# A change to a kernel

A Trainium2 kernel in Tile. Each change is traced through the code before it is run; then its result is given, and at the end why.

## The inputs

From the reference program:

~~~python
D_MODEL = 1024
BATCH = 1
SEQ = 512
DEPTH = 1
N_META = 16
BLOCK_Q = 128
DIFF_HEADS = 8
DIFF_HEAD_DIM = 64
DIFF_V_DIM = 2 * DIFF_HEAD_DIM
DIFF_QK = DIFF_HEADS * 2 * DIFF_HEAD_DIM
DIFF_WIDTH = DIFF_HEADS * DIFF_V_DIM
SB_HEADS = 16
SB_HEAD_DIM = 64
SB_WIDTH = SB_HEADS * SB_HEAD_DIM
IN_SIZES = [DIFF_QK, DIFF_QK, DIFF_WIDTH, DIFF_WIDTH,
            SB_WIDTH, SB_WIDTH, SB_WIDTH, SB_WIDTH,
            D_MODEL, D_MODEL]
IN_OFFSETS = [int(v) for v in np.cumsum(IN_SIZES)[:-1]]
N_IN = int(sum(IN_SIZES))
DN_ALPHA = (2.0 * DEPTH) ** 0.25
DN_BETA = (8.0 * DEPTH) ** -0.25
LN_EPS = 1e-5
RMS_EPS = 1e-5
kernel_name = 'hybrid_diffattn_stickbreaking_gated_merge'
_drawn_inputs = setup_inputs
def setup_inputs(seed: int = 0) -> dict:
    key = jax.random.key(seed)
    ks = jax.random.split(key, 14)
    f32 = jnp.float32
    x = jax.random.normal(ks[0], (BATCH, SEQ, D_MODEL), f32)
    meta_tokens = jax.random.normal(ks[1], (N_META, D_MODEL), f32)
    emb_ln_g = 1.0 + 0.02 * jax.random.normal(ks[2], (D_MODEL,), f32)
    emb_ln_b = 0.02 * jax.random.normal(ks[3], (D_MODEL,), f32)
    col_scale = np.concatenate([np.full((n,), DN_BETA if i in (2, 6) else 1.0, np.float32)
                                for i, n in enumerate(IN_SIZES)])
    w_in = jax.random.normal(ks[4], (DEPTH, D_MODEL, N_IN), f32) * (D_MODEL ** -0.5) * jnp.asarray(col_scale)
    b_gate = 0.01 * jax.random.normal(ks[5], (DEPTH, 2, D_MODEL), f32)
    diff_lambda = 0.1 * jax.random.normal(ks[6], (DEPTH, 4, DIFF_HEAD_DIM), f32)
    diff_subln_g = 1.0 + 0.02 * jax.random.normal(ks[7], (DEPTH, DIFF_V_DIM), f32)
    w_br_diff = jax.random.normal(ks[8], (DEPTH, DIFF_WIDTH, D_MODEL), f32) * (DIFF_WIDTH ** -0.5) * DN_BETA
    w_br_sb = jax.random.normal(ks[9], (DEPTH, SB_WIDTH, D_MODEL), f32) * (SB_WIDTH ** -0.5) * DN_BETA
    w_out = jax.random.normal(ks[10], (DEPTH, D_MODEL, D_MODEL), f32) * (D_MODEL ** -0.5) * DN_BETA
    ln_g = 1.0 + 0.02 * jax.random.normal(ks[11], (DEPTH, D_MODEL), f32)
    ln_b = 0.02 * jax.random.normal(ks[12], (DEPTH, D_MODEL), f32)
    return {'x': x, 'meta_tokens': meta_tokens, 'emb_ln_g': emb_ln_g, 'emb_ln_b': emb_ln_b,
            'w_in': w_in, 'b_gate': b_gate, 'diff_lambda': diff_lambda, 'diff_subln_g': diff_subln_g,
            'w_br_diff': w_br_diff, 'w_br_sb': w_br_sb, 'w_out': w_out, 'ln_g': ln_g, 'ln_b': ln_b}
def setup_inputs(seed=0):
    import zlib
    import numpy as np
    out = dict(_drawn_inputs(seed))
    spreads = {}
    factors = {'meta_tokens': 4.293,
     'emb_ln_g': 2.765,
     'emb_ln_b': 2.734,
     'b_gate': 34.679,
     'diff_lambda': 5.519,
     'diff_subln_g': 34.807,
     'ln_g': 7.984,
     'ln_b': 8.168}
    for name, (base, spread) in spreads.items():
        noise = np.random.default_rng([zlib.crc32(name.encode()), seed]).standard_normal(out[name].shape)
        drawn = base * np.exp(spread * noise) if base else spread * noise
        out[name] = __import__('jax').numpy.asarray(drawn.astype(out[name].dtype))
    for name, factor in factors.items():
        out[name] = (out[name] * factor).astype(out[name].dtype)
    return out
~~~

## The kernel

This version passes the check below. Parts that the changes do not touch are left out, as marked.

~~~python
from contextlib import ExitStack
import concourse.bass as bass
import concourse.tile as tile
from concourse import mybir
from concourse.bass import ds, ts
from concourse.masks import make_identity
from concourse._compat import with_exitstack
F32 = mybir.dt.float32
F32R = mybir.dt.float32r
BF16 = mybir.dt.bfloat16
AF = mybir.ActivationFunctionType
ALU = mybir.AluOpType
PSUM = bass.MemoryType.PSUM
P = 128
D = 1024
KT = D // P
S = 512
M = 16
L = M + S
NB = S // P
H2 = L // 2
EPS = 1e-5
LAM_INIT = 0.8 - 0.6
DN_ALPHA = 2.0 ** 0.25
NKEY = [M + P * (i + 1) for i in range(NB)]
AOFF = [0, 256, 640, 1152]
AW = 1792
ZOFF = [0, 144, 416, 816]
ZW = 1344
# ... lines 30 to 37 stand in the diff
def hybrid_block_kernel(ctx: ExitStack, tc: tile.TileContext, x, meta, emb_g, emb_b, w_in, b_gate,
                        diff_lambda, subln_g, w_br_d, w_br_s, w_out, ln_g, ln_b, out):
    nc = tc.nc
    v, s, g, pe = nc.vector, nc.scalar, nc.gpsimd, nc.tensor
    w_in = w_in[0].rearrange("(k p) n -> p k n", p=P)
    w_br_d = w_br_d[0].rearrange("(k p) n -> p k n", p=P)
    w_br_s = w_br_s[0].rearrange("(k p) n -> p k n", p=P)
    w_out = w_out[0].rearrange("(k p) n -> p k n", p=P)
    const = ctx.enter_context(tc.tile_pool(name="const", bufs=1))
    hpool = ctx.enter_context(tc.tile_pool(name="hT", bufs=1))
    wpool = ctx.enter_context(tc.tile_pool(name="w", bufs=3))
    ypool = ctx.enter_context(tc.tile_pool(name="y", bufs=1))
    gpool = ctx.enter_context(tc.tile_pool(name="g", bufs=6))
    dram = ctx.enter_context(tc.tile_pool(name="dram", bufs=1, space=bass.MemoryType.DRAM))
    early = ExitStack()
    apool = early.enter_context(tc.tile_pool(name="a", bufs=3))
    pj = ctx.enter_context(tc.tile_pool(name="pj", bufs=3, space=PSUM))
    psc = ctx.enter_context(tc.tile_pool(name="psc", bufs=2, space=PSUM))
    ptp = ctx.enter_context(tc.tile_pool(name="ptp", bufs=2, space=PSUM))
    pav = ctx.enter_context(tc.tile_pool(name="pav", bufs=1, space=PSUM))
    UNITS = [("d", h) for h in range(8)] + [("s", p) for p in range(8)]
    seq = [("qd", 0), ("qd", 1), ("kd", 0), ("vd", 0)]
    for u, (kind, n) in enumerate(UNITS):
        if u + 1 < len(UNITS):
            other, i = UNITS[u + 1]
# ... lines 63 to 70 stand in the diff
    items, names, loads = [], [], []
    for n, (kind, i) in enumerate(seq):
        if kind in ("BD", "BS", "wd", "ws"):
            if kind[0] == "B":
                tiles = [(w_br_d if kind == "BD" else w_br_s)[:, :, ts(2 * i + m, P)] for m in range(2)]
            else:
                tiles = [w_in[:, :, ds(COL[x + kind[1]] + i * P, P)] for x in "kv"]
            (a11, a12), (a21, a22) = [[w[:, ts(k, 4)] for k in range(2)] for w in tiles]
            ring = "rawa" if kind[0] == "B" else "rawk"
            o = len(loads)
            if ring == "rawa":
                loads += [(a11, None, "raw"), (a21, (a11,), ring), (a21, (a22,), ring), (a12, None, "raw"), (a22, None, "raw")]
                items += [o, o + 1, (o + 2, o), o + 3, o + 2, o + 4, (None, o + 3)]
            else:
                loads += [(a11, None, "raw"), (a21, (a11,), ring), (a21, (a22, a11), ring), (a12, None, "raw"),
                          (a21, (a22,), ring), (a22, None, "raw")]
                items += [o, o + 1, o + 2, o + 3, o + 4, o + 5, (o + 2, o + 3)]
        elif n < 4:
            items += [None, None]
        else:
            c = COL[kind] + i * P
            items += [len(loads), len(loads) + 1]
            loads += [(w_in[:, ts(k, 4), c:c + P], None, "raw") for k in range(2)]
        names += [(kind, i)] * (len(items) - len(names))
    for c in range(2):
        loads += [(w_out[:, k, ts(c, 512)], None, "raw") for k in range(KT)]
    WOUT = len(loads) - 2 * KT
    left = [0] * len(loads)
    for item in items:
        for l in item if isinstance(item, tuple) else [item]:
            if l is not None:
                left[l] += 1
    for l in range(WOUT, len(loads)):
        left[l] = 1
    raw0 = ypool.tile([P, 4, KT, P], F32, tag="ys", name="raw0")
    raws, second, split, sums, later = {}, {}, [], {}, []
    rings = {"raw": (6, []), "rawk": (5, []), "rawa": (4, [])}
    sum_loads, other_loads = [[l for l, x in enumerate(loads) if (x[2] == "rawk") == y] for y in (True, False)]
    state = {"h": 0, "n": 0, "ahead": 4}
    pools = {"raw": wpool}
    def first_load(n):
        kind, i = seq[n]
        nc.sync.dma_start(raw0[:, n], w_in[:, :, ds(COL[kind] + i * P, P)])
    def fetch(most=99):
        for order in (sum_loads, other_loads):
            while order and most:
# ... lines 117 to 123 left out
                if more is not None:
# ... lines 125 to 127 left out
                    else:
                        for n in range(len(more)):
                            later.append((state["n"] + 3 + 3 * n, lambda l=l: added(l)))
                        later.sort(key=lambda x: x[0])
                raws[l] = raw
                log.append(order.pop(0))
                most -= 1
    def added(l):
        if second.get(l):
            placed(second[l].pop(0), ORDERED[3:])
# ... lines 138 to 148 left out
    def hi(h):
        assert len(split) == h
        item = items[h]
        assert not second.get(item)
        raw = raw0[:, h // 2, ts(h % 2, 4)] if item is None else sums.pop(h) if isinstance(item, tuple) else raws[item]
        wh, wl = [wpool.tile([P, 4, P], F32R, tag=w, name=w, bufs=6) for w in ("wh", "wl")]
        split.append((raw, wh, wl))
        s.copy(wh, raw)
# ... lines 157 to 171 left out
    def take(kind, i, count=2):
        h = state["h"]
        assert names[h:h + count] == [(kind, i)] * count, (names[h:h + count], kind, i)
# ... lines 175 to 185 left out
    def placed(work, engines=ORDERED):
        ins = nc.cur_bb.bb.instructions
        n = len(ins)
        work()
        for e in engines:
            new = next((i for i in ins[n:] if i.engine == e), None)
            old = next((ins[m] for m in range(n - 1, max(n - 400, 0), -1) if ins[m].engine == e), None)
            if new is not None and old is not None:
                follow(new, old)
    def keep_order(first, engines=ORDERED):
        before = {}
# ... lines 197 to 246 left out
    hTh = hpool.tile([P, KT, 48 + L], F32R, tag="hTh", name="hTh")[:, :, 48:]
    hTl = hpool.tile([P, KT, 48 + L], F32R, tag="hTl", name="hTl")[:, :, 48:]
# ... lines 249 to 269 left out
    def rstd(i, shift=False):
# ... lines 271 to 273 left out
        if shift:
            nmr[i] = rp.tile([P, 1], F32, tag="nmr", name="nmr")
            g.tensor_tensor(nmr[i], mv[:, 0:1], negone, op=ALU.mult)
            g.tensor_tensor(nmr[i], nmr[i], rs, op=ALU.mult)
    def norm_s(i, o):
        s.activation(xns[i][:, o], xts[i][:, o], AF.Identity, scale=xrs[:, i:i + 1], bias=nmr[i])
    def norm_v(i, o):
        v.tensor_scalar(xns[i][:, o], xts[i][:, o], xmv[:, i, 0:1], xrs[:, i:i + 1], op0=ALU.subtract, op1=ALU.mult)
# ... lines 282 to 284 left out
    A0 = [[apool.tile([P, S], F32R, tag=f"A{c}", name=f"A{c}") for c in range(2)] for n in range(2)]
# ... lines 286 to 289 left out
    def q_lo(n):
        for c, own, _ in reversed(HEADS):
            v.scalar_tensor_tensor(A0[n][c][HI], pss[n][own], 0.125, A0[n][0][own].bitcast(F32), op0=ALU.mult,
# ... lines 293 to 299 left out
    def pair_of(name, dtype=F32, n=L):
# ... lines 301 to 307 left out
    def scaled(b, k, eng=s):
# ... lines 309 to 311 left out
        else:
            v.tensor_scalar(o, i, cols[:, k:k + 1], cols[:, 8 + k:9 + k], op0=ALU.mult, op1=ALU.add)
    def query(n, o, w, k):
        pe.matmul(pss[n][:, ds(o, w)], raw0[:, n, k, :], hF[k][:, ds(M + o, w)], start=(k == 0), stop=(k == KT - 1))
    HALF = slice(M, M + 256), slice(M + 256, L)
    def high(half, k, copy):
        copy(hTh[:, k, HALF[half]], hF[k][:, HALF[half]])
# ... lines 319 to 328 left out
    def norm0():
        norm_v(0, X0)
        norm_s(0, X1)
        s.copy(cols[:, :16], av0[:, :16])
    def mnorm():
        v.tensor_scalar(mn, mt, mmv[:, 0:1], mrs, op0=ALU.subtract, op1=ALU.mult)
# ... lines 335 to 340 left out
    def meta():
        o = hM
        tmv = tm[:, :KT * M].rearrange("p (k m) -> p k m", k=KT)
        v.tensor_tensor(o, tmv, cols[:, 0:8].unsqueeze(2).to_broadcast([P, KT, M]), op=ALU.mult)
# ... lines 345 to 352 left out
    def lam0():
        for c in range(2):
            v.tensor_tensor_reduce(lscr, lamb[:, 2 * c, :], lamb[:, 2 * c + 1, :], 1.0, 0.0, ALU.mult, ALU.add,
# ... lines 356 to 360 left out
    steps = dict(a=scaled, d=lambda b, k: scaled(b, k, v), x=lambda b, k: query(0, P * b, P, k),
                 y=lambda h, k: query(1, 256 * h, 256, k), s=lambda h, k: high(h, k, s.copy),
                 h=lambda h, k: high(h, k, v.tensor_copy), l=low, N=norms, S=stat)
    steps["t"] = lambda i, j: turn(i, tps[i // 2], range(2 * j, 2 * j + 2))
    steps["F"] = fill
    steps["H"], steps["L"] = lambda n, c: hi(2 * n + c), lambda n, c: lo(2 * n + c)
    words = dict(lam0=lam0, lam1=lam1, lam2=lam2, hm=lambda: s.copy(hTh[:, :, :M], hM), lm=low_meta, norm0=norm0, mnorm=mnorm, mturn=mturn, meta=meta, more=more_banks,
                 m0=lambda: stats(4, 0), m1=lambda: stats(4, 1), mr=lambda: rstd(4))
    def order(text):
        for step in text.split():
            if step in words:
                words[step]()
            else:
                steps[step[0]](*map(int, step[1:]))
# ... lines 375 to 387 left out
    s.copy(cols[:, 16:33], tm[:, 128:145])
    s.mul(g08, cols[:, 32:33], 1.0 - LAM_INIT)
    start.close()
    def proj_tok(res, kind, i):
        n = take(kind, i)
        ps = pj.tile([P, 512], F32, tag="pj", name="ps")
        for k in range(KT):
            if k % 4 == 0:
                prep(n + k // 4 + state["ahead"])
            _, wh, wl = split[n + k // 4]
            pe.matmul(ps, wh[:, k % 4, :], hTh[:, k, M:], start=(k == 0), stop=False)
            pe.matmul(ps, wh[:, k % 4, :], hTl[:, k, M:], start=False, stop=False)
            pe.matmul(ps, wl[:, k % 4, :], hTh[:, k, M:], start=False, stop=(k == KT - 1))
            if k < KT - 1:
                yield 0.64
        res.append(ps)
    def proj_pos(res, kind, i):
        n = take(kind, i)
        for c in range(2):
            ps = pj.tile([P, 512], F32, tag="pj", name="ps")
            if n > 4:
                prep(n + c + state["ahead"])
            for k in range(KT):
                _, wh, wl = split[n + k // 4]
                for m, (a, b) in enumerate(((wh, hTh), (wh, hTl), (wl, hTh))):
                    pe.matmul(ps[:, :H2], a[:, k % 4, :], b[:, k, ts(c, H2)], start=(k == 0 and m == 0),
                              stop=(k == KT - 1 and m == 2))
                if k < KT - 1:
                    yield 0.33
            res.append(ps)
            if c == 0:
                yield 0.33
    def gate(n, j, y, store=None):
        res = []
        yield from proj_tok(res, "g" + n, j)
        sg = gpool.tile([P, S], F32, tag="sg", name="sg")
        s.activation(sg, res[0], AF.Sigmoid)
        v.tensor_tensor(sg, res[0], sg, op=ALU.mult)
        y = y()
        g.tensor_tensor(y, sg, y, op=ALU.mult)
# ... lines 428 to 433 stand in the diff
        yield from proj_tok(res, "m" + "ds"[c], j)
        if t is None:
            t = gpool.tile([P, S], F32, tag="sg", name=f"sm{c}")
        s.activation(t, res[0], AF.Sigmoid, bias=cols[:, 16 + 8 * c + j:17 + 8 * c + j])
        sm[c, j] = t
        yield 0.64
    def run(proj, steps=()):
        steps, now = sorted(steps, key=lambda x: x[0]), 0.0
        for part in proj:
            for dt in part:
                now += dt
                while steps and steps[0][0] <= now:
                    steps.pop(0)[1]()
        for _, step in steps:
            step()
    with tc.tile_pool(name="att", bufs=1) as ap:
        apads = []
        for n in range(2):
            a = ap.tile([P, AW], F32, name=f"apad{n}")
            for i in range(NB):
                g.memset(a[:, AOFF[i] + NKEY[i]:(AOFF + [AW])[i + 1]], 0.0)
            apads.append(a)
        tails = {}
        v4d = ap.tile([P, P], F32R, name="v4d")
        v4s = ap.tile([P, 4, 64], F32R, name="v4s")
        for n in ("d", 0, 1):
            tails[n] = (v4d if n == "d" else v4s[:, 2 * n:2 * n + 2].rearrange("p c d -> p (c d)"),
                        ap.tile([P, 32], F32R, name=f"a4{n}"))
        for t in (v4d, v4s, *(tails[n][1] for n in tails)):
            g.memset(t.bitcast(F32), 0.0)
        E = [ap.tile([P, ZW], F32, name=f"e{c}") for c in range(2)]
        diag, staged = [], []
        K = [ap.tile([P, 2, L], F32R, name=f"k{c}") for c in range(2)]
        for c in range(2):
            g.memset(K[c][HI, 1, :].bitcast(F32), 0.0)
        def stage_q(unit, kind, n):
            res = []
            yield from proj_tok(res, "q" + kind, n)
            ps = res[0]
            A = [apool.tile([P, S], F32R, tag=f"A{c}", name=f"A{c}") for c in range(2)]
            low = gpool.tile([P, S], F32R, tag="sg", name="low")
            s.activation(A[0], ps, AF.Copy, scale=0.125)
            v.scalar_tensor_tensor(low, ps, 0.125, A[0].bitcast(F32), op0=ALU.mult, op1=ALU.subtract)
            for o, src in ((A[1][LO], A[0][HI]), (A[1][HI], low[HI]), (A[0][HI], low[LO])):
                nc.sync.dma_start(o.bitcast(F32), src.bitcast(F32))
            unit["A"] = A
            yield 0.64
        def stage_k(unit, kind, n, direct=False):
            pss = []
            proj = proj_pos(pss, "k" + kind, n)
            for m in range(2):
                while len(pss) == m:
                    yield next(proj, 0.33)
                o, ps = ts(m, H2), pss[m][:, :H2]
                if direct:
                    s.copy(K[0][LO, 0, o], ps[LO])
                    v.tensor_tensor(K[0][LO, 1, o], ps[LO], K[0][LO, 0, o].bitcast(F32), op=ALU.subtract)
                    s.copy(K[0][HI, 0, o], ps[LO])
                    s.copy(K[1][HI, 0, o], ps[HI])
                    v.tensor_tensor(K[1][LO, 1, o], ps[HI], K[1][HI, 0, o].bitcast(F32), op=ALU.subtract)
                    s.copy(K[1][LO, 0, o], ps[HI])
                    continue
                t = ap.tile([P, 2, H2], F32R, tag="ks", name="ks", bufs=2)
                s.copy(t[:, 0], ps)
                v.tensor_tensor(t[:, 1], ps, t[:, 0].bitcast(F32), op=ALU.subtract)
                staged.append((o, t))
        def store_k():
            for o, t in staged:
                for c, own, _ in HEADS:
                    nc.sync.dma_start(K[c][LO, :, o].bitcast(F32), t[own].bitcast(F32))
                    nc.sync.dma_start(K[c][HI, 0, o].bitcast(F32), t[own, 0].bitcast(F32))
            staged.clear()
        def stage_v(unit, kind, n):
            pss = []
            proj = proj_pos(pss, "v" + kind, n)
            vT = ap.tile([P, L], F32, tag="vT", name="vT")
            for m in range(2):
                while len(pss) == m:
                    yield next(proj, 0.33)
                s.copy(vT[:, ts(m, H2)], pss[m][:, :H2])
            unit["vT"] = vT
        def input_sums(k):
            g.tensor_copy(hP[k][:, :, :M], hM[:, k:k + 5:4])
            b11, b12, b21, b22 = [hP[k][:, m, ts(n, H2)] for m in range(2) for n in range(2)]
            v.tensor_tensor(b22, b12, b22, op=ALU.subtract)
            v.tensor_tensor(b12, b11, b12, op=ALU.subtract)
            v.tensor_tensor(b11, b22, b11, op=ALU.subtract)
            v.tensor_tensor(b21, b11, b21, op=ALU.add)
            h, l = tS[0][:, k:k + 5:4], pair_of("tl", F32R)
            s.copy(h, hP[k])
            v.tensor_tensor(l, hP[k], h.bitcast(F32), op=ALU.subtract)
            tL.append(l)
        def stage_kv(unit, kind, n):
            i = take("w" + kind, n, 7)
            x, z, y = [pj.tile([P, 512], F32, tag="pj", name="q")[:, :H2] for m in range(3)]
# ... lines 529 to 535 stand in the diff
                prep(i + q + state["ahead"])
                _, wh, wl = split[i + q]
                bh, bl, m, half = of[b]
                for k in range(4):
                    h, l = bh[:, m + k, ts(half, H2)], bl[m + k][:, ts(half, H2)]
                    for j, (a, b) in enumerate(((wh, h), (wh, l), (wl, h))):
                        pe.matmul(bank, a[:, k, :], b, start=start and k == 0 and j == 0,
                                  stop=k == 3 and j == 2, skip_group_check=not start)
                    yield 0.36
            def keys(m, src):
                t = ap.tile([P, 2, H2], F32R, tag="ks", name="ks", bufs=2)
                s.copy(t[:, 0], src)
                v.tensor_tensor(t[:, 1], src, t[:, 0].bitcast(F32), op=ALU.subtract)
                staged.append((ts(m, H2), t))
            yield from product(0, x, 0)
            s.copy(u, x)
            yield from product(1, z, 5)
            s.copy(z7, z)
            yield from product(2, x, 4, False)
            s.copy(vT[:, :H2], x)
            yield from product(3, y, 1)
            v.tensor_tensor(u, y, u, op=ALU.add)
            keys(0, u)
            yield from product(4, x, 3, False)
            v.tensor_tensor(vT[:, H2:], z7, x, op=ALU.subtract)
            yield from product(5, z, 6, False)
            v.tensor_tensor(vT[:, :H2], z, vT[:, :H2], op=ALU.subtract)
            unit["vT"] = vT
            yield from product(6, x, 2, False)
            keys(1, x)
            store_k()
        def values(unit, kind):
            vT = unit["vT"]
            tv = ptp.tile([P, 512], F32, tag="tp", name="tv")
            for j in range(4):
                pe.transpose(tv[:, ts(j, P)], vT[:, ts(j, P)], ident)
# ... lines 572 to 574 left out
            pe.transpose(t4, vT[:, 512:528], ident)
            if kind == "d":
                V = V.rearrange("p (c j d) -> p c j d", c=2, j=4)
                V = [V[:, c] for c in range(2)]
                s.copy(V[0][:, :3, :], tvv[:, :3, :])
                v.tensor_tensor(V[1][:, :3, :], tvv[:, :3, :], V[0][:, :3, :].bitcast(F32), op=ALU.subtract)
                vf = ap.tile([P, P], F32, tag="vf", name="vf")
                s.copy(vf, tvv[:, 3, :])
                v4 = tails["d"][0]
                s.copy(v4[:M], t4)
                s.copy(v4[32:32 + M], t4)
                v.tensor_tensor(v4[64:64 + M], t4, v4[:M].bitcast(F32), op=ALU.subtract)
                unit["V"] = V, vf
            else:
                V = V.rearrange("p (j c d) -> p j c d", j=4, c=4)
                for h, l, src in ((V[:, :, 0:4:3], V[:, :, 1:3], tvv.rearrange("p j (c d) -> p j c d", c=2)),
                                  (v4s[:M, 0:4:3], v4s[:M, 1:3], t4.rearrange("p (c d) -> p c d", c=2))):
                    s.copy(h, src)
                    v.tensor_tensor(l, src, h.bitcast(F32), op=ALU.subtract)
                s.copy(v4s[32:32 + M, 0:4:3], t4.rearrange("p (c d) -> p c d", c=2))
                unit["V"] = [V[:, :, 2 * c:2 * c + 2].rearrange("p j c d -> p j (c d)") for c in range(2)]
        def logits(A, K, i):
            nk, q = NKEY[i], A[:, ts(i, P)]
            for k0, n in [(0, nk)] if nk <= 512 else [(0, H2), (H2, H2)]:
# ... lines 599 to 601 left out
                yield ps, k0, n
        def transposed(ta, a, head):
# ... lines 604 to 608 left out
            def split(t, w, n, o=0):
                h = ap.tile([P, w], F32R, tag=f"ah{n}", name=f"ah{n}")
                l = ap.tile([P, w], F32R, tag=f"al{n}", name=f"al{n}")
                s.copy(h, t[:, o:o + w])
                v.tensor_tensor(l, t[:, o:o + w], h.bitcast(F32), op=ALU.subtract)
                return h, l
            def part0():
                t0 = ptp.tile([P, 512], F32, tag="tp", name="t0")
                for i in range(4):
                    full(t0, i * P, i, 0)
                ta[0] = split(t0, 512, 0)
            def part1():
                t1 = ptp.tile([P, 512], F32, tag="tp", name="t1")
                strip(t1, 0, 0)
                strip(t1, 416, 3, rot=False)
                for i in range(1, 4):
                    full(t1, 32 + (i - 1) * P, i, 1)
                ta[1] = split(t1, 416, 1)
                a4, t4 = tails[head][1], t1[:M, 416:448]
                s.copy(a4[:M], t4)
                if head == "d":
                    s.copy(a4[64:64 + M], t4)
                v.tensor_tensor(a4[32:32 + M], t4, a4[:M].bitcast(F32), op=ALU.subtract)
            def part2():
# ... lines 633 to 638 left out
                ta[2] = split(t2, 288, 2)
                if head == "d":
                    ta[3] = ap.tile([P, 160], F32, tag="ah3", name="af3")
                    s.copy(ta[3], t2[:, 288:448])
                else:
                    ta[3] = split(t2, 160, 3, 288)
            return [part0, part1, part2]
        biases = []
        def d_scores(unit, h):
            A = unit["A"]
            bias = ap.tile([P, L], F32, tag="bias", name="bias", bufs=2)
            if h == 0:
                g.iota(bias, pattern=[[-1, L]], base=400, channel_multiplier=1, allow_small_or_imprecise_dtypes=True)
                g.affine_select(bias, bias, pattern=[[-1, L]], compare_op=ALU.is_ge, fill=1e30, base=400,
                                channel_multiplier=1)
            g.tensor_scalar(bias, biases[-1] if h else bias, 0.5 if h else -0.5, None, op0=ALU.mult)
            biases.append(bias)
            a = apads[h % 2]
            mn = ap.tile([P, NB, 2, 2], F32, tag="mn", name="mn", bufs=2)
            zs = ap.tile([P, NB, 2], F32, tag="zs", name="zs", bufs=2)
            rz = ap.tile([P, NB, 2], F32, tag="rz", name="rz", bufs=2)
            for i in reversed(range(NB)):
                nk = NKEY[i]
                e = [E[c][:, ZOFF[i]:ZOFF[i] + nk] for c in range(2)]
                for c in range(2):
                    m = mn[:, i, c, :]
                    for n, (ps, k0, use) in enumerate(logits(A[c], K[c], i)):
                        if n == 1:
                            yield
                        b0 = 384 - P * i + k0
                        v.tensor_tensor_reduce(e[c][:, k0:k0 + use], ps[:, :use], bias[:, b0:b0 + use], -1.0, 3e38,
                                               ALU.add, ALU.min, m[:, n:n + 1])
                    if nk > 512:
                        v.tensor_tensor(m[:, 0:1], m[:, 0:1], m[:, 1:2], op=ALU.min)
                    s.activation(e[c], e[c], AF.Exp, scale=-1.0, bias=m[:, 0:1], accum_out=zs[:, i, c:c + 1])
                    if c == 0:
                        yield
                r = rz[:, i, :]
                v.reciprocal(r, zs[:, i, :])
                v.tensor_scalar(r[:, 1:2], r[:, 1:2], nlam, None, op0=ALU.mult)
                v.tensor_scalar(e[0], e[0], r[:, 0:1], None, op0=ALU.mult)
                v.scalar_tensor_tensor(a[:, AOFF[i]:AOFF[i] + nk], e[1], r[:, 1:2], e[0], op0=ALU.mult, op1=ALU.add)
                yield
        def d_values(unit, ta):
            (vh, vl), vf = unit["V"]
            v4, a4 = tails["d"]
            av = pav.tile([P, 512], F32, tag="av", name="av")
            unit["av"] = av
            pe.matmul(av, vh[:, 0, :], ta[0][0], start=True, stop=False)
            pe.matmul(av[:, QOFF[3]:], vf, ta[3], start=False, stop=False)
            pe.matmul(av[:, QOFF[4]:], v4, a4, start=False, stop=False)
            for j in range(1, 3):
                o = av[:, QOFF[j]:]
                pe.matmul(o, vh[:, j, :], ta[j][0], start=False, stop=False)
                pe.matmul(o, vh[:, j, :], ta[j][1], start=False, stop=False)
                pe.matmul(o, vl[:, j, :], ta[j][0], start=False, stop=False)
            pe.matmul(av, vh[:, 0, :], ta[0][1], start=False, stop=False)
            pe.matmul(av, vl[:, 0, :], ta[0][0], start=False, stop=True)
            sq = ap.tile([P, S], F32, tag="sq", name="sq")
            s.activation(sq, av, AF.Square)
            sqh = gpool.tile([P, S], F32R, tag="sg", name="sqh")
            sql = gpool.tile([P, S], F32R, tag="sg", name="sql")
            s.copy(sqh, sq)
            g.tensor_tensor(sql, sq, sqh.bitcast(F32), op=ALU.subtract)
            unit["sq"] = sqh, sql
        def d_norm(unit, h):
            av, sq = unit["av"], unit["sq"]
            ms = ptp.tile([P, 512], F32, tag="tp", name="ms")
            pe.matmul(ms, onesm, sq[0], start=True, stop=False)
            pe.matmul(ms, onesm, sq[1], start=False, stop=True)
            r = ap.tile([P, S], F32, tag="sq", name="r")
# ... lines 710 to 715 left out
            behind("act", h == 7)
            y = gpool.tile([P, S], F32, tag="sg", name="yd")
            v.scalar_tensor_tensor(y, av, g08, r, op0=ALU.mult, op1=ALU.mult)
            nc.sync.dma_start(kept["d"][h], y)
        def s_scores(unit, c, first):
            A = unit["A"]
            a = apads[c]
            sg, om = E
            for i in reversed(range(NB)):
                nk, z0 = NKEY[i], ZOFF[i]
                for n, (ps, k0, use) in enumerate(logits(A[c], K[c], i)):
                    if n == 1:
                        yield
                    o = ds(z0 + k0, use)
                    s.activation(om[:, o], ps[:, :use], AF.Sigmoid, scale=-1.0)
                    behind("act", first)
                    s.activation(sg[:, o], ps[:, :use], AF.Sigmoid)
                    behind("act", first)
                rev = om[:, z0:z0 + nk][:, ::-1]
                v.tensor_tensor_scan(rev, rev, diag[0][:, L - nk:][:, ::-1], 0.0, ALU.mult, ALU.max)
                v.tensor_tensor(a[:, ds(AOFF[i], nk - 1)], sg[:, ds(z0, nk - 1)], om[:, ds(z0 + 1, nk - 1)],
                                op=ALU.mult)
                yield
        def s_values(unit, c, p, ta):
            V = unit["V"]
            v4, a4 = tails[c]
            own, oth = ((LO, HI), (HI, LO))[c]
            av = pav.tile([P, 512], F32, tag="av", name="av")
            pe.matmul(av, V[c][:, 0, :], ta[0][0], start=True, stop=False)
            pe.matmul(av[:, QOFF[4]:], v4, a4, start=False, stop=False)
            for j in range(1, 4):
                o = av[:, QOFF[j]:]
# ... lines 748 to 753 stand in the diff
            placed(lambda: g.dma_start(unit["y"][own], half[own], accum_op=ALU.add), ORDERED[3:])
        def keys_values(unit, kind, n):
            if UNITS.index((kind, n)) >= SEVEN:
                return [stage_kv(unit, kind, n)]
            return [stage_k(unit, kind, n), stage_v(unit, kind, n)]
        def spread(gen, t0, dt, count):
# ... lines 760 to 766 stand in the diff
        for half in range(2):
            prep(8 + half)
        run([stage_v(units[0], *UNITS[0])])
        keep_order(first)
        pending = []
        for u, (kind, n) in enumerate(UNITS):
            unit = units[u]
            if u + 4 == SEVEN:
                pools["rawk"] = ap
            last = u + 1 == len(UNITS)
            proj = [] if last else keys_values(units[u + 1], *UNITS[u + 1])
            if u + 2 < len(UNITS):
                proj.append(stage_q(units[u + 2], *UNITS[u + 2]))
            steps = pending + [(0.6, lambda unit=unit: values(unit, kind))]
# ... lines 781 to 797 stand in the diff
                    diag.append(ap.tile([P, L], F32, tag="bias", name="diag", bufs=2))
                    g.memset(diag[0], 0.0)
                    g.tensor_copy(diag[0][:, L - P:], ident)
                    for a in apads:
                        for i in range(NB):
                            g.memset(a[:, ds(AOFF[i] + NKEY[i] - 1, 1)], 0.0)
                if last:
                    ydT = [pair_of("ydT", n=S) for k in range(4)]
                    ydT = [ydT[k % 4][:, k // 4, :] for k in range(8)]
                    ysT = ypool.tile([P, 8, S], F32, tag="ys", name="ysT")
                    ysT = [ysT[:, k, :] for k in range(8)]
                    unit["y"] = ysT[7]
                    def fill_in(y, of):
                        placed(lambda: nc.sync.dma_start(y, of), [mybir.EngineType.SP])
                    fill_in(ydT[7], kept["d"][7])
                    for m, (y, of) in enumerate(((ydT, "gd"), (ysT, "gs"))):
                        for j in range(7):
                            steps.append((1.3 + 1.5 * (7 * m + j), lambda o=y[j], x=kept[of][j]: fill_in(o, x)))
# ... lines 816 to 825 stand in the diff
                    parts = transposed(ta, apads[c], c)
                    steps += [(7.0 + 6.5 * c + 0.7 * m, f) for m, f in enumerate(parts)]
                    steps.append((10.5 + 6.5 * c, lambda c=c, ta=ta: s_values(unit, c, n, ta)))
            run(proj, steps)
    early.close()
    first = len(nc.cur_bb.bb.instructions)
    lp = ctx.enter_context(tc.tile_pool(name="late", bufs=1))
    lr = ctx.enter_context(tc.tile_pool(name="later", bufs=2))
    pools["rawa"] = lp
    LEFT, RIGHT = ts(0, 256), ts(1, 256)
    def operands(y):
        gh, gl = [lp.tile([P, 7, 4, 256], F32R, tag=n, name=n) for n in ("gh", "gl")]
        def part(i):
            a, b = y[i], y[i + 4]
            t = lp.tile([P, 4, 256], F32, tag="tmp", name="t", bufs=2)
            v.tensor_tensor(t[:, 0, :], a[:, LEFT], a[:, RIGHT], op=ALU.subtract)
            v.tensor_tensor(t[:, 2, :], a[:, RIGHT], b[:, RIGHT], op=ALU.subtract)
            v.tensor_tensor(t[:, 1, :], t[:, 2, :], a[:, LEFT], op=ALU.subtract)
            v.tensor_tensor(t[:, 3, :], t[:, 1, :], b[:, LEFT], op=ALU.add)
            for o, src in ((slice(0, 1), a[:, LEFT].unsqueeze(1)), (slice(1, 3), b.rearrange("p (a n) -> p a n", a=2)),
                           (slice(3, 7), t)):
                s.copy(gh[:, o, i, :], src)
                v.tensor_tensor(gl[:, o, i, :], src, gh[:, o, i, :].bitcast(F32), op=ALU.subtract)
        return (gh, gl), [lambda i=i: part(i) for i in range(4)]
    def pair(kind, p, G, t, done):
        h = take(kind, p, 7)
        gh, gl = G
        of = [(pj, "pj")] * 3 if p % 2 == 0 else [(psc, "sc"), (psc, "sc"), (ptp, "tp")]
        x, z, y = [pool.tile([P, 512], F32, tag=tag, name="q")[:, :256] for pool, tag in of]
        tmp = lp.tile([P, 4, 256], F32, tag="tmp", name="t", bufs=2)
        u, z7, w = c11, c22, c21 = [tmp[:, n, :] for n in range(3)]
        def product(q, bank, n, start=True):
            prep(h + q + state["ahead"])
            _, wh, wl = split[h + q]
            for k in range(4):
                for m, (a, b) in enumerate(((wh, gh), (wh, gl), (wl, gh))):
                    pe.matmul(bank, a[:, k, :], b[:, n, k, :], start=start and k == 0 and m == 0, stop=k == 3 and m == 2,
                              skip_group_check=not start)
                yield 0.35
        yield from product(0, x, 0)
        s.copy(u, x)
        yield from product(1, z, 5)
        s.copy(z7, z)
        yield from product(2, x, 4, False)
        s.copy(w, x)
        yield from product(3, y, 1)
        v.tensor_tensor(c11, y, u, op=ALU.add)
        yield from product(4, x, 3, False)
        v.tensor_tensor(c22, z7, x, op=ALU.subtract)
        v.tensor_tensor(t[0][:, LEFT], t[0][:, LEFT], c11, op=ALU.mult)
        v.tensor_tensor(t[1][:, RIGHT], t[1][:, RIGHT], c22, op=ALU.mult)
        yield from product(5, z, 6, False)
        v.tensor_tensor(c21, z, w, op=ALU.subtract)
        v.tensor_tensor(t[1][:, LEFT], t[1][:, LEFT], c21, op=ALU.mult)
        done(1)
        yield from product(6, x, 2, False)
        v.tensor_tensor(t[0][:, RIGHT], x, t[0][:, RIGHT], op=ALU.mult)
        done(0)
    MD = [sm[0, j] if j < 3 else lp.tile([P, S], F32, tag="td", name="td", bufs=5) for j in range(8)]
    G, parts = operands(ydT)
    early_ms = [gpool.tile([P, S], F32, tag="sg", name="sm1") for j in range(2)]
    run([merge_gate(0, j, MD[j]) for j in range(3, 8)] + [merge_gate(1, j, early_ms[j]) for j in range(2)],
        [(3.5 + 7.5 * i, f) for i, f in enumerate(parts)])
    for p in range(4):
        run([pair("BD", p, G, MD[2 * p:2 * p + 2], lambda m: None)])
    ss = [pair_of("ss", n=S) for j in range(3)]
    MS = early_ms + [t[:, j, :] for t in ss for j in range(2)]
    G, parts = operands(ysT)
    run([merge_gate(1, j, MS[j]) for j in range(2, 7)], [(0.3 + 5.5 * i, f) for i, f in enumerate(parts)])
    MH = [None] * KT
    ML = ypool.tile([P, KT, S], F32R, tag="ys", name="ml")
    def rounded(j):
        pool, tag, bufs = (gpool, "sg", 6) if j < 3 else (lp, "td", 5)
        MH[j] = pool.tile([P, S], F32R, tag=tag, name="mh", bufs=bufs)
        s.copy(MH[j], MS[j])
    def rest(j):
        v.tensor_tensor(ML[:, j, :], MS[j], MH[j].bitcast(F32), op=ALU.subtract)
    def merged(j):
# ... lines 904 to 908 left out
        later.append((state["n"] + wait, lambda: rounded(j)))
        later.append((state["n"] + wait + 1, lambda: rest(j)))
        later.sort(key=lambda x: x[0])
    def split_out(c, k):
        l = WOUT + c * KT + k
        raw = raws[l].rearrange("p a b -> p (a b)")
        s.copy(WO[c][0][:, k, :], raw)
# ... lines 916 to 921 left out
    for p in range(4):
        steps = []
        if p == 3:
            run([merge_gate(1, 7, MS[7])], [(4.4, further)])
            WO = [[hpool.tile([P, KT, 512], F32R, tag=f"hT{x}", name=f"wo0{x}") for x in "hl"]]
            steps = [(0.8 + 1.6 * k, lambda k=k: split_out(0, k)) for k in range(5)]
        run([pair("BS", p, G, MS[2 * p:2 * p + 2], lambda m, p=p: merged(2 * p + m))], steps)
# ... lines 929 to 939 left out
    def residual(t, c):
        hr = hrs[t][c]
        v.scalar_tensor_tensor(hr, hr, xmv[:, t, 0:1], vec["eg", c], op0=ALU.subtract, op1=ALU.mult)
        v.scalar_tensor_tensor(hr, hr, xrs[:, t:t + 1], vec["eb", c], op0=ALU.mult, op1=ALU.add)
# ... lines 944 to 950 left out
    WO.append([lp.tile([P, KT, 512], F32R, tag=f"g{x}", name=f"wo1{x}") for x in "hl"])
# ... lines 952 to 959 left out
    for c in range(2):
        for t in range(NB):
            st, final = sts[t], t == NB - 1
            for o, w in [(0, 256), (256, 256)] if final and c else [(0, 512)]:
# ... lines 964 to 968 left out
                for n, (k, (m, w)) in enumerate(products):
                    pe.matmul(ps, MH[k][:, ts(t, P)] if m == "h" else ML[:, k, ts(t, P)], WO[c]["hl".index(w)][:, k, r],
                              start=(n == 0), stop=(n == 3 * KT - 1))
                if o == 0:
                    for work in MEANWHILE[NB * c + t]:
                        work()
# ... lines 975 to 977 left out
                v.scalar_tensor_tensor(hr[:, r], hr[:, r], DN_ALPHA, ps, op0=ALU.mult, op1=ALU.add)
# ... lines 979 to 987 left out
            def shift(c, o, w):
                a = hrs[t][c][:, ds(o, w)]
                v.scalar_tensor_tensor(a, a, mv[:, 0:1], lgb[0][:, ds(512 * c + o, w)], op0=ALU.subtract, op1=ALU.mult)
            def scale(c, o, w):
                a = hrs[t][c][:, ds(o, w)]
                v.scalar_tensor_tensor(a, a, rs, lgb[1][:, ds(512 * c + o, w)], op0=ALU.mult, op1=ALU.add)
# ... lines 994 to 1008 left out
def kernel(**inputs):
# ... lines 1010 to 1012 left out
    from concourse import mybir as _mybir
    from concourse.bass_utils import run_bass_kernel_spmd as _run
    nc = _bacc.Bacc("TRN2", target_bir_lowering=False, num_devices=1)
    arrays, args = {}, []
    for name in _INS:
        a = _np.ascontiguousarray(inputs[name])
        arrays[f"in_{name}_dram"] = a
        args.append(nc.dram_tensor(f"in_{name}_dram", a.shape, _mybir.dt.from_np(a.dtype), kind="ExternalInput").ap())
    for i, (shape, dtype) in enumerate(_OUTS):
        dt = _mybir.dt.from_np(_np.dtype(dtype))
        args.append(nc.dram_tensor(f"out_{i}_dram", shape, dt, kind="ExternalOutput").ap())
# ... lines 1024 to 1028 left out
~~~

## The check

Each version is built for the chip and then run in the instruction-level simulator with its race detector on. The run must end, and the outputs must be finite and agree with the reference within bounds. A version can fail by a data race, a semaphore race, a deadlock, NaN or inf, wrong values, a read of memory that it has not written, or a refusal by the build. The simulator fills memory that was never written with NaN and refuses most reads of bytes that still belong to an earlier tile. Tile gives a tile its slot at its first write; tiles of one tag take their slots in the order in which the code first writes them, while other ready work may be reordered; a deadlock over slots is found when the kernel is built.

## Change 1, to the kernel above

~~~diff
--- before.py
+++ after.py
@@ -30,8 +30,9 @@
 COL = dict(qd=0, kd=1024, vd=2048, gd=3072, qs=4096, ks=5120, vs=6144, gs=7168, md=8192, ms=9216)
 ORDERED = [mybir.EngineType.PE, mybir.EngineType.DVE, mybir.EngineType.Activation, mybir.EngineType.Pool]
 WARM = 14
-SEVEN = 8
-TD = (0.85, 11.0, 14.5)
+SEVEN = 5
+TD = [(0.85, 11.0, 14.5), (0.95, 13.0, 16.5)]
+GATE_AT = {4: 0, 5: 1, 6: 2, 7: 3, 8: 4, 10: 5, 12: 6}
 QOFF = [0, 96, 224, 352, 480]
 LO, HI = slice(0, 64), slice(64, 128)
 @with_exitstack
@@ -63,8 +64,10 @@
             seq += [(x + other, i) for x in ("w" if u + 1 >= SEVEN else "kv")]
             if u + 2 < len(UNITS):
                 seq.append(("q" + UNITS[u + 2][0], UNITS[u + 2][1]))
+            if u in GATE_AT:
+                seq.append(("gd", GATE_AT[u]))
             if kind == "s":
-                seq += [("gd", n), ("gs", n)]
+                seq.append(("gs", n))
     seq += [("gd", 7), ("md", 0), ("md", 1), ("md", 2), ("gs", 7)]
     seq += [("md", j) for j in range(3, 8)] + [("ms", 0), ("ms", 1)] + [("BD", p) for p in range(4)]
     seq += [("ms", j) for j in range(2, 7)] + [("BS", p) for p in range(3)] + [("ms", 7), ("BS", 3)]
@@ -428,6 +431,26 @@
         if store is not None:
             nc.sync.dma_start(store, y)
         yield 0.64
+    def raw_gate(j, store):
+        res = []
+        yield from proj_tok(res, "gd", j)
+        t = gpool.tile([P, S], F32, tag="sg", name="gr")
+        s.copy(t, res[0])
+        nc.sync.dma_start(store, t)
+        yield 0.64
+    def late_gate(ap, y, projected, store):
+        t = []
+        def load():
+            t.extend(gpool.tile([P, S], F32, tag="sg", name=x) for x in ("gr", "yd"))
+            nc.sync.dma_start(t[0], projected)
+            nc.sync.dma_start(t[1], y)
+        def work():
+            sg = ap.tile([P, S], F32, tag="sq", name="sg")
+            s.activation(sg, t[0], AF.Sigmoid)
+            v.tensor_tensor(t[0], t[0], sg, op=ALU.mult)
+            g.tensor_tensor(t[1], t[0], t[1], op=ALU.mult)
+            nc.sync.dma_start(store, t[1])
+        return load, work
     sm = {}
     def merge_gate(c, j, t=None):
         res = []
@@ -529,7 +552,7 @@
             if not kvt:
                 kvt.append(pair_of("kvt"))
             u, z7 = kvt[0][:, 0, :H2], kvt[0][:, 0, H2:]
-            vT = kvt[0][:, 1, :] if UNITS.index((kind, n)) % 2 == 0 else ap.tile([P, L], F32, tag="vT", name="vT")
+            vT = kvt[0][:, 1, :] if (UNITS.index((kind, n)) - SEVEN) % 2 == 0 else ap.tile([P, L], F32, tag="vT", name="vT")
             of = [(hTh, [hTl[:, k] for k in range(KT)], m, n) for m, n in ((0, 0), (4, 0), (4, 1))]
             of += [(tS[0], [tL[k % 4][:, k // 4] for k in range(KT)], m, n) for m, n in ((0, 1), (0, 0), (4, 1), (4, 0))]
             def product(q, bank, b, start=True):
@@ -748,6 +771,8 @@
                 pe.matmul(o, V[c][:, j, :], ta[j][0], start=False, stop=False)
                 pe.matmul(o, V[c][:, j, :], ta[j][1], start=False, stop=False)
             pe.matmul(av, V[c][:, 0, :], ta[0][1], start=False, stop=True)
+            if "y" not in unit:
+                unit["y"] = gpool.tile([P, S], F32, tag="sg", name="ys")
             half = ap.tile([P, S], F32, tag="sq", name="half")
             s.copy(half[own], av[oth])
             s.copy(unit["y"][own], av[own])
@@ -760,7 +785,7 @@
             return [(t0 + dt * m, lambda: next(gen)) for m in range(count)]
         units = [{} for _ in UNITS]
         tS, tL, kvt = [], [], []
-        kept = {x: [dram.tile([P, S], F32, name=f"{x}{j}") for j in range(8)] for x in ("d", "gd", "gs")}
+        kept = {x: [dram.tile([P, S], F32, name=f"{x}{j}") for j in range(8)] for x in ("d", "r", "gd", "gs")}
         for n in range(2):
             units[n]["A"] = A0[n]
         run([stage_k(units[0], *UNITS[0], True)], [(2.7, then)])
@@ -781,17 +806,19 @@
             pending = []
             if u + 1 < SEVEN:
                 steps.append((9.2, store_k))
-            if u + 4 in (SEVEN + 1, SEVEN + 2):
+            if u in range(SEVEN - 5, SEVEN - 1):
                 if not tS:
                     tS.append(ypool.tile([P, KT, L], F32R, tag="ys", name="tS"))
-                for m in range(2):
-                    steps.append((5.0 + 6.0 * m, lambda k=2 * (u + 3 - SEVEN) + m: placed(lambda: input_sums(k))))
+                steps.append((8.0, lambda k=u + 5 - SEVEN: placed(lambda: input_sums(k))))
+            if u in GATE_AT:
+                proj.append(raw_gate(GATE_AT[u], kept["r"][GATE_AT[u]]))
             if kind == "d":
                 ta = {}
-                steps += spread(d_scores(unit, n), 0.0, TD[0], 10)
+                dt, t0, t1 = TD[u in GATE_AT]
+                steps += spread(d_scores(unit, n), 0.0, dt, 10)
                 parts = transposed(ta, apads[n % 2], "d")
-                steps += [(TD[1] + 0.7 * m, f) for m, f in enumerate(parts)]
-                steps.append((TD[2], lambda: d_values(unit, ta)))
+                steps += [(t0 + 0.7 * m, f) for m, f in enumerate(parts)]
+                steps.append((t1, lambda: d_values(unit, ta)))
                 pending = [(3.0 if n < 7 else 5.8, lambda unit=unit, n=n: d_norm(unit, n))]
             else:
                 if n == 0:
@@ -816,10 +843,8 @@
                     proj += [gate("d", n, lambda: ydT[7]), merge_gate(0, 0), merge_gate(0, 1), merge_gate(0, 2),
                              gate("s", n, lambda: ysT[7])]
                 else:
-                    yd, unit["y"] = [gpool.tile([P, S], F32, tag="sg", name=x) for x in ("yd", "ys")]
-                    nc.sync.dma_start(yd, kept["d"][n])
-                    proj += [gate("d", n, lambda yd=yd: yd, kept["gd"][n]),
-                             gate("s", n, lambda unit=unit: unit["y"], kept["gs"][n])]
+                    steps += zip((12.0, 24.0), late_gate(ap, *(kept[x][n] for x in ("d", "r", "gd"))))
+                    proj.append(gate("s", n, lambda unit=unit: unit["y"], kept["gs"][n]))
                 for c in range(2):
                     ta = {}
                     steps += spread(s_scores(unit, c, n == 0), (2.0 + 4.3 * c) if n == 0 else 4.4 * c, 0.85, 5)
~~~

### Trace

**Step 1. The diff, hunk by hunk.**
- Constants: `SEVEN` 8→5, `TD` becomes two triples, and `GATE_AT` sends units 4,5,6,7,8,10,12 to gates 0..6.
- `seq`: `("gd", GATE_AT[u])` is placed after the q entry, and s units keep only `("gs", n)`.
- `raw_gate` and `late_gate`: `sg` tiles of `gpool`, one `sq` tile of `ap`, and DRAM `kept["r"]`.
- `stage_kv`: the parity that picks `vT` is counted from `SEVEN`.
- `s_values`: `unit["y"]` is created there if absent, tag `sg`.
- `kept` gains `"r"`.
- Loop: `input_sums` runs one k per unit at 8.0 for u=0..3, `raw_gate` is appended, and the d timings change.
- s units: the load is at 12.0, the late work at 24.0, and only `gate("s", ...)` is projected.

**Step 2. Does `seq` still match the order of `take`?** At u=4, `seq` adds wd 5, qd 6, gd 0, while `proj` is `stage_kv`, `stage_q`, `raw_gate(0)`. At u=8 the entries are ws 1, qs 2, gd 4, gs 0, and `proj` has the same order. At u=14 they are ws 7 and gs 6, since u+2=16 gives no q and 14 is not in `GATE_AT`. The tail starting at `("gd", 7)` serves u=15. The assertion in `take` holds.

**Step 3. `"wd"` for diff heads 5, 6, 7.** The items loop accepts `"wd"`, and `COL["k"+"d"]` and `COL["v"+"d"]` exist. `take("wd", 5, 7)` finds the seven items of that branch. `pools["rawk"] = ap` now happens at u=1, and the first `stage_kv` is in run u=4. That is the same distance as before (4, then 7).

**Step 4. `tS` takes the single `ys` slot from `raw0` at u=0.** Are there later readers of `raw0`? Its readers are `query` and the splits of items 4..7 (items of the first four entries are None). `proj_pos` for vd 0 takes items 6 and 7 before the loop. All are traced ahead of `input_sums(0)`, so the slot can be released. `input_sums` runs with k=0,1,2,3 at u=0..3, and the first product that uses `tS` is at u=4. `pair_of` has left-out lines, but the sequence of its calls (four `tl`, then `kvt`) is unchanged.

**Step 5. The `vT` parity.** Unit 5 gives 0, hence `kvt[0][:, 1]`, unit 6 gives the `ap` tile, and unit 15 gives 10, hence `kvt` again. Neighbouring units alternate, and `values` reads at 0.6 of the next run, before that run's `stage_kv` writes the other buffer. This closes.

**Step 6. K in d units.** `stage_kv` ends at 7·4·0.36 = 10.08 and calls `store_k` there. `d_scores` has ten pieces, the last at 9·0.95 = 8.55 in a run with a raw gate. The logits that read K are therefore traced before the overwrite. Run u=4 is 10.08+5.12+5.12 = 20.32 long, so `d_values` at 16.5 lies inside it.

**Step 7. DRAM `r`.** Gate j is written at u=4,5,6,7,8,10,12 and read by `late_gate` at u=8+j, that is 8..14. The last is written at 12 and read at 14. `kept["d"][n]` is stored by `d_norm` at the latest in run 8 (n=7), and `late_gate` uses n≤6. Writers come first.

**Step 8. Operands of `late_gate`.** The Scalar engine reads SBUF `t[0]` and writes the `sq` tile. Vector and Pool then work on SBUF only. No PSUM operand goes to Pool. `raw_gate` evacuates PSUM with `s.copy`, which is legal. `steps += zip(...)` gives (time, function) pairs, as `run` expects.

**Step 9. `sg` slots, six.** In an s run `low`, raw `gr`, late `gr`, `yd`, `unit["y"]` and the gate's `sg` may overlap, six in all. Each short one is released by work traced soon after it. No cycle shows.

**Step 10. Is `unit["y"]` whole when the s gate reads it?** `gate` does `y = y()` and then `g.tensor_tensor(y, sg, y, op=ALU.mult)` over all 128 partitions. The halves come from `s_values`: `s.copy(unit["y"][own], av[own])` and the accumulating DMA into `unit["y"][own]`, with own = LO for c=0 and HI for c=1. Their steps are at `10.5 + 6.5 * c`, so 10.5 and 17.0. The gate's read is traced after `proj_tok`, whose seven yields sum to 4.48.
- u=8: 10.08+5.12+5.12+4.48 = 24.80, after 17.0.
- u=9, 11, 13 (no raw gate): 10.08+5.12+4.48 = 19.68, after 17.0.
- u=10, 12: 24.80.
- u=14: there is no `stage_q` and no raw gate, so 10.08+4.48 = 14.56, **before 17.0**.

Before the change, u=14 also had the projected d gate: 10.08+5.12+4.48 = 19.68, which was late enough.

**Step 11. Following u=14.** At 10.5, `s_values` for c=0 creates `ys` and writes partitions 0..63 only. At 14.56 the generator reaches the Pool multiply before yielding, so `run` cannot fire the 17.0 step first. The multiply reads partitions 64..127 of `ys`, which nobody has written under that tile. Then `nc.sync.dma_start(store, y)` stores it to `kept["gs"][6]`. Only after that does the step at 17.0, in program order, write `unit["y"][HI]`. Tile takes dependencies from program order, so it makes the c=1 write wait for the multiply and cannot turn the order round. Is there another writer of the HI half? `if "y" not in unit` only names the tile, and no memset of it appears. The slot held other `sg` tiles before, so its upper half is old bytes of an earlier tile.

**Step 12. Can `now` be larger at u=14?** `product` yields 0.36 four times for each of seven calls, and the printed body of `stage_kv` has no other yield. The step at 17.0 is printed and has no special case for n=6. The finding stands on any schedule.

**Step 13. Weighing.** Sequence, slots, K ordering and the DRAM `r` traffic close. The certain fault is in s unit 6 (u=14): removing the projected d gate shortened the run, so the s gate multiplies `unit["y"]` before head half c=1 has been written. The forecast is a refused read of bytes not written under that tile. Wrong values would come only if such a read were let through.

Verdict before the run: it reads memory that it has not written, or goes out of bounds (chance of passing: 4 in 100).

### Result

The version read memory that it had not written, or went out of bounds.

~~~text
RuntimeError: Attempt to read data for sbuf tensor ys_6523 (id: 920) accessed memory that's potentially conflicting with
  - ys_5647 (line 775, id: 795)
~~~

## Trying a fix

Steps 10 and 11 found this: `ys_6523` is the tile read and `ys_5647`, made on line 775, the earlier `sg` tile whose bytes remain. In s unit 6, c=1's `s_values` must precede 14.56; advancing its transposes too keeps its operands ready.

~~~diff
--- before.py
+++ after.py
@@ -850,6 +850,7 @@
                     steps += spread(s_scores(unit, c, n == 0), (2.0 + 4.3 * c) if n == 0 else 4.4 * c, 0.85, 5)
                     parts = transposed(ta, apads[c], c)
-                    steps += [(7.0 + 6.5 * c + 0.7 * m, f) for m, f in enumerate(parts)]
-                    steps.append((10.5 + 6.5 * c, lambda c=c, ta=ta: s_values(unit, c, n, ta)))
+                    apart = 4.0 if n == 6 else 6.5
+                    steps += [(7.0 + apart * c + 0.7 * m, f) for m, f in enumerate(parts)]
+                    steps.append((10.5 + apart * c, lambda c=c, ta=ta: s_values(unit, c, n, ta)))
             run(proj, steps)
     early.close()
~~~

In s unit 6 the c=1 scores end at 7.8, the transposes fall at 11.0, 11.7 and 12.4, and `s_values` at 14.5, before the multiply at 14.56. The c=0 values at 10.5 still precede the c=1 transposes, so the single `ah` and `al` slots are released in order. The margin of 0.06 exceeds rounding. The remaining risk is a second fault among six `sg` slots that the refused read hid. Chance of passing: 82 in 100.

The patched version passed the check.

The pass confirms that tracing both `s_values` calls before the multiply ends the refused read. The patch cures the fault: `HI` now has its writer first, and the whole change stays. It spaces unit 6's two halves by 4.0 instead of 6.5 and leaves a margin of 0.06 that later timing edits could consume. Holding back the s gate at u=14 would be another place to mend. The patched version was not run on a chip.

## Why change 1 failed

The deciding rule is Tile's: it takes dependencies from trace order, so a read waits only for writers traced before it. Until the change, the d gate projected in the run u=14 put the s gate's read behind both writers in that order; nothing else in the code did.

By the code a chip would be harmed too: stale data times the gate goes to `kept["gs"][6]`, which the last unit reloads into `ysT` (not run).

The trace in hindsight. Steps 10 and 11 decided it, and their numbers hold when recounted: 10.08, 4.48, 14.56, 19.68 and 24.80. Step 11's old bytes are borne out by the message.

Step 4 partly rests on the left-out body of `pair_of`. Step 9, "No cycle shows", was argued without a full count of live `sg` tiles. The failing build got as far as a simulator read, so Tile found no slot deadlock in it. The trace named no second fault, and the patched version's pass shows none.

To carry over. When projections are moved out of a run whose steps fire on accumulated yield time, add up the yields again for every run, above all the last ones that have fewer stages. Compare each consumer's time with the step that writes the last part of its operand.
